# A change to a kernel

A Trainium2 kernel in raw Bass. Each change is traced through the code before it is run; then its result is given, and at the end why.

## The inputs

From the reference program:

~~~python
D_MODEL = 1024
BATCH = 1
SEQ = 256
DEPTH = 2
N_MIXERS = 2
HEAD_DIM = 64
N_HEADS = D_MODEL // HEAD_DIM
ATTN_WIDTH = N_HEADS * HEAD_DIM
ROPE_THETA = 10000.0
NORM_EPS = 1e-6
NSA_KV_HEADS = 2
NSA_GROUP = N_HEADS // NSA_KV_HEADS
NSA_KV_WIDTH = NSA_KV_HEADS * HEAD_DIM
NSA_BRANCHES = 3
CMP_LEN = 32
CMP_STRIDE = 16
CMP_HIDDEN = 256
SLC_LEN = 64
SLC_TOP = 16
WIN_LEN = 512
NSA_IN = ATTN_WIDTH + 6 * NSA_KV_WIDTH + ATTN_WIDTH + NSA_BRANCHES * N_HEADS
SLC_Q_BLOCK = 32
WIN_Q_BLOCK = 128
DIL_PATTERNS = ((128, 1), (512, 4), (2048, 16))
DIL_GROUP_HEADS = (N_HEADS - 2 * (N_HEADS // 3), N_HEADS // 3, N_HEADS // 3)
DIL_IN = 4 * ATTN_WIDTH
DIL_Q_BLOCK = 32
DEPTH_2 = 1
CONV_A_WIDTH = 512
CONV_A_K = 3
DN_HEADS = 8
DN_DK = 128
DN_DV = 128
DN_CONV_K = 5
CHUNK = 64
DN_QK = DN_HEADS * DN_DK
DN_VW = DN_HEADS * DN_DV
N_BRANCH = 2
D_FF = 2816
N_MOD = 9
EPS = 1e-6
IN_COLS = sum(SPLIT_SIZES)
SPLIT_OFFSETS = tuple(int(v) for v in np.cumsum(SPLIT_SIZES)[:-1])
def setup_inputs(seed=0):
    out = dict(first_inputs(seed))
    for name, value in second_inputs(seed + 1).items():
        if name != "x":
            out[name + "_2"] = value
    return out
def setup_inputs(seed=0):
    import zlib
    import numpy as np
    out = dict(_drawn_inputs(seed))
    spreads = {}
    factors = {'norm_g': 3.882,
     'ada_b': 3.415,
     'nsa_pe_k': 8.0,
     'nsa_pe_v': 7.076,
     'nsa_ck_w1': 3.04,
     'nsa_ck_w2': 2.987,
     'norm_ffn1_2': 5.51,
     'norm_mix_2': 2.919,
     'a_log_fwd_2': 2.958,
     'dn_norm_2': 63.535,
     'norm_ffn2_2': 21.918,
     'norm_final_2': 8.697}
    for name, (base, spread) in spreads.items():
        noise = np.random.default_rng([zlib.crc32(name.encode()), seed]).standard_normal(out[name].shape)
        drawn = base * np.exp(spread * noise) if base else spread * noise
        out[name] = jnp.asarray(drawn.astype(out[name].dtype))
    for name, factor in factors.items():
        out[name] = (out[name] * factor).astype(out[name].dtype)
    return out
~~~

## The kernel

This version passes the check below. Parts that the changes do not touch are left out, as marked.

~~~python
from contextlib import ExitStack
import numpy as np
import concourse.bass as bass
from concourse import mybir
P = 128
T = 256
TT = T // P
D = 1024
KC = D // P
NH, DH = 16, 64
G, HG = 2, 8
SCALE = DH ** -0.5
CMP_LEN, CMP_STRIDE, CMP_HIDDEN = 32, 16, 256
NCMP = (T - CMP_LEN) // CMP_STRIDE + 1
D_FF = 2816
FFN_OUTS = D_FF // 256
FC = D_FF // P
DN_HEADS, DN_D = 8, 128
CONV_A = 512
EPS = 1e-6
NEG = -1e30
FLOOR = -1e25
F32 = mybir.dt.float32
F32R = mybir.dt.float32r
ALU = mybir.AluOpType
ACT = mybir.ActivationFunctionType
AX = mybir.AxisListType.X
UNIT = 2048
RING = 3
SPLIT = 2
POOL_STAGES = ("nsa", "dil", "ffn1_up", "qkv", "ba", "ca", "ffn2_up")
DIL_MASK = ((0, 6, "window"), (6, 11, 4), (11, 16, 16))
N_LEVELS = 7
# ... lines 34 to 36 left out
    def add(name, a):
        nonlocal at
        a = np.asarray(a, np.float32).reshape(P, -1)
        parts.append(a)
        where[name] = (at, at + a.shape[1])
        at += a.shape[1]
# ... lines 43 to 74 left out
CONST_TABLE, CONST_AT = constants()
class Plan:
    def __init__(self, stages):
        self.units = []
        self.count = {"split": 0, "pe": 0, "ada": 0}
        self.outputs = {}
        self.freers = []
        self.ada_at = {}
        self.slot_total = [0] * RING
        self.arrive = []
        for kind, key, lots, freers in stages:
            first = len(self.units)
            consumer = {"ada": "ada", "pe": "pe", "gemm": "split"}[kind]
            for dmas in lots:
                slot = len(self.units) % RING
                self.slot_total[slot] += 16 * len(dmas)
                self.arrive.append(self.slot_total[slot])
                self.units.append((dmas, consumer, self.count[consumer]))
                self.count[consumer] += 1
            units = list(range(first, len(self.units)))
            if kind == "ada":
                for u in units:
                    self.ada_at[u] = key[1]
            if kind == "gemm":
                self.outputs[key] = (len(self.freers), units)
                self.freers.append(freers)
            else:
                self.outputs[key] = (None, units)
        self.rest_of = {}
        count = {"pool": 0, "dve": 0}
        for (stage, _), (_, units) in self.outputs.items():
            who = "pool" if stage in POOL_STAGES else "dve"
            for u in units:
                if self.units[u][1] == "split":
                    self.rest_of[u] = (who, count[who])
                    count[who] += 1
        self.split_units = [u for u, (_, who, _) in enumerate(self.units) if who == "split"]
    def free_count(self, eng, tt, o):
        return sum(eng in f[tt] for f in self.freers[:o + 1])
def column_units(w, width_cols, kc_total, kc=4):
    lots = []
    for k0 in range(0, kc_total, kc):
        kn = min(kc, kc_total - k0)
        dmas, at = [], 0
        for ap, c0, cn in w:
            dmas.append((ap[k0 * P:(k0 + kn) * P, c0:c0 + cn].rearrange("(k p) n -> p k n", p=P), kn, width_cols, at, cn))
            at += cn
        lots.append(dmas)
    return lots
ARENA = 22400
UP_AT = 2048
LAST_BLOCK = 2
QKV = 3 * DN_HEADS * DN_D
Z_AT = 3 * CONV_A + QKV
BA_AT = Z_AT + DN_HEADS * DN_D
GATE_W = 416
def first_stages(A):
    both = {0: ("dve", "act"), 1: ("dve", "act")}
    dve, act = {0: ("dve",), 1: ("dve",)}, {0: ("act",), 1: ("act",)}
    gated = {0: ("gated",), 1: ("gated",)}
    ada0, ada1 = A["ada_w"][0], A["ada_w"][1]
    w, o, ck, cv = A["nsa_w_in"][0], A["nsa_w_out"][0], A["nsa_ck_w1"][0], A["nsa_cv_w1"][0]
    dw, do = A["dil_w_in"][0], A["dil_w_out"][0]
    a2 = A["w_ada_2"][0]
    def ada(n):
        src = (ada0, ada1, a2)[min(n // 6, 2)]
        c = 512 * (n - 6 * min(n // 6, 2))
        return ("ada", ("ada", n), column_units([(src, c, 512)], 512, KC), None)
    def gemm(stage, j, ap, c, n, freers, kc=KC):
        return ("gemm", (stage, j), column_units([(ap, c, n)], n, kc), freers)
    s = [ada(n) for n in range(4)]
    s += [gemm("nsa", 2, w, 1024, 512, both), ada(4), gemm("nsa", 3, w, 1536, 512, both), ada(5)]
    s += [gemm("nsa", 0, w, 0, 512, both), ada(6), gemm("nsa", 1, w, 512, 512, both), ada(7)]
    s += [("pe", ("cmp", 0), column_units([(ck, 0, 256)], 256, 16, 8), None),
          ("pe", ("cmp", 1), column_units([(cv, 0, 256)], 256, 16, 8), None)]
    s += [gemm("nsa", 4, w, 2048, 512, act), ada(8), gemm("nsa", 5, w, 2560, 304, act), ada(9)]
    s += [gemm("nsa_out", j, o, 512 * j, 512, gated) for j in range(2)]
    for j in range(8):
        s.append(gemm("dil", j, dw, 512 * j, 512, dve if j < 4 else act))
        s.append(ada(10 + j))
    s += [gemm("dil_out", j, do, 512 * j, 512, gated) for j in range(2)]
    return s, ada, gemm
def second_stages(A, ada, gemm):
    dve, act = {0: ("dve",), 1: ("dve",)}, {0: ("act",), 1: ("act",)}
    gated = {0: ("gated",), 1: ("gated",)}
    s = []
    def ffn(name, up, down, adas):
        for j in range(FFN_OUTS):
            s.append(("gemm", (name + "_up", j),
                      column_units([(up, 256 * j, 256), (up, D_FF + 256 * j, 256)], 512, KC), dve))
            if j < len(adas):
                s.append(ada(adas[j]))
        for j in range(2):
            s.append(gemm(name + "_down", j, down, 512 * j, 512, gated, FC))
    ffn("ffn1", A["w_ffn1_up_2"][0], A["w_ffn1_down_2"][0], range(18, 24))
    w = A["w_in_2"][0]
    for j in range(6):
        s.append(gemm("qkv", j, w, 3 * CONV_A + 512 * j, 512, act))
    both = {0: ("dve", "act"), 1: ("dve", "act")}
    s.append(gemm("ba", 0, w, BA_AT, GATE_W, both))
    for j in range(3):
        s.append(gemm("ca", j, w, CONV_A * j, CONV_A, (act, act, dve)[j]))
    for j in range(2):
        s += [gemm("z", j, w, Z_AT + 512 * j, 512, act), ada(24 + j)]
    for j in range(4):
        s += [gemm("gate", j, w, BA_AT + GATE_W * (j + 1), GATE_W, act), ada(26 + j)]
    for j in range(2):
        s.append(gemm("a_out", j, A["w_a_out_2"][0], 512 * j, 512, dve, CONV_A // P))
    for j in range(2):
        s.append(gemm("b_out", j, A["w_b_out_2"][0], 512 * j, 512, dve))
    for j in range(2):
        s.append(gemm("mix_out", j, A["w_out_2"][0], 512 * j, 512, gated))
    ffn("ffn2", A["w_ffn2_up_2"][0], A["w_ffn2_down_2"][0], [])
    return s
def second_turns():
    t = turns("norm2", 4, "dve") + turns("ffn1_h", FFN_OUTS, "dve") + turns("norm3", 4, "dve")
    t += turns("qkv", 12) + turns("prod", 2) + turns("cab", 2, "dve") + turns("v", 4) + turns("grow", 1, "act")
    t += turns("y_b", 4, "dve") + turns("merged", 4, "dve")
    return t + turns("norm4", 4, "dve") + turns("ffn2_h", FFN_OUTS, "dve")
def turns(name, n, reader=None):
    return [(name, b, reader or ("act", "dve")[b % 2]) for b in range(n)]
def left_order(last_block):
    names = [("norm0", 4), ("nsa_o", 4), ("norm1", 4), ("dil_o", 4)]
    if last_block == 2:
        names += [("norm2", 4), ("ffn1_h", FFN_OUTS), ("norm3", 4), ("y_a", 2), ("y_b", 4), ("merged", 4),
                  ("norm4", 4), ("ffn2_h", FFN_OUTS)]
    return [(n, b) for n, k in names for b in range(k)]
class Chain:
    def __init__(self, eng, sem):
        self.eng, self.sem, self.n = eng, sem, 0
    def __call__(self, ins):
        self.mark(ins)
        self.wait()
    def mark(self, ins):
        self.n += 1
        ins.then_inc(self.sem, 1)
    def wait(self):
        self.eng.wait_ge(self.sem, self.n)
def build(nc, A, const_ap, out, last_block=2):
    ctx = ExitStack()
    with ctx:
        def sb(name, shape, dtype=F32):
            return ctx.enter_context(nc.sbuf_tensor(name, shape, dtype))
        def sem(name):
            return ctx.enter_context(nc.semaphore(name))
        const = sb("const", [P, CONST_TABLE.shape[1]])
        def C(name):
            a, b = CONST_AT[name]
            return const[:, a:b]
        ident, ones = C("ident"), C("ones")
        ring = sb("ring", [P, RING, UNIT])
        x = sb("x", [P, TT, D])
        xn = sb("xn", [P, TT, D])
        lhs_hi = sb("lhs_hi", [P, KC, T], F32R)
        lhs_lo = sb("lhs_lo", [P, KC, T], F32R)
        rows = sb("rows", [P, 3, P])
        cols = sb("cols", [P, 3, P])
        c_act = sb("c_act", [P, 2 * KC])
        ada_acc = sb("ada_acc", [P, 2, 512])
        mod_shift = sb("mod_shift", [P, 5, KC])
        mod_tmp = sb("mod_tmp", [P, 4])
        mod_scale = sb("mod_scale", [P, 5, KC])
        gate_row = sb("gate_row", [P, 2, D])
        y_gated = xn[:, 0, :].rearrange("p (t n) -> p t n", t=2)
        left_tmp = sb("left_tmp", [P, 2, 512])
        stat = sb("stat", [P, 7, 3, TT])
        arena_at = -(-nc.sbuf_base // 32) * 32
        arena = sb("arena", [P, ARENA])
        parts_at = -(-nc.sbuf_base // 32) * 32
        w_parts = sb("w_parts", [P, 2 * SPLIT * UNIT], F32R)
        w_hi = w_parts[:, 0:SPLIT * UNIT].rearrange("p (s n) -> p s n", s=SPLIT)
        w_lo = w_parts[:, SPLIT * UNIT:].rearrange("p (s n) -> p s n", s=SPLIT)
        lane_mem = nc.alloc_sbuf_tensor_at("lane_mem", [P, 2 * SPLIT * UNIT], F32, offset=parts_at)
        up_hi = nc.alloc_sbuf_tensor_at("up_hi", [P, FC, T], F32R, offset=arena_at + 4 * UP_AT)
        up_lo = nc.alloc_sbuf_tensor_at("up_lo", [P, FC, T], F32R, offset=arena_at + 4 * (UP_AT + FC * T))
        bank = [ctx.enter_context(nc.psum_tensor(f"bank{i}", [P, 512], F32))[:, :] for i in range(8)]
        class Space:
            def __init__(self, at=0, memory=None, end=ARENA):
                self.at, self.memory, self.end = at, arena if memory is None else memory, end
            def take(self, *shape):
                n = 1
                for s in shape:
                    n *= s
                assert self.at + n <= self.end, (self.at, n)
                view = self.memory[:, self.at:self.at + n]
                self.at += n
                names = "abcd"[:len(shape)]
                if len(shape) > 1:
                    view = view.rearrange(f"p ({' '.join(names)}) -> p {' '.join(names)}",
                                          **dict(zip(names, shape)))
                return view
        landed = [sem(f"landed{i}") for i in range(RING)]
        pe_units = sem("pe_units")
        hi_ready = sem("hi_ready")
        lo_ready = {e: sem("lo_ready_" + e) for e in ("dve", "pool")}
        parts_used = sem("parts_used")
        left_hi, left_lo = sem("left_hi"), sem("left_lo")
        ada_units = sem("ada_units")
        gemm_tile0 = sem("gemm_tile0")
        y_ready = [sem(f"y_ready{t}") for t in range(TT)]
        bank_free = {(e, t): sem(f"bank_free_{e}{t}") for e in ("dve", "act") for t in range(TT)}
        bank_free.update({("gated", t): y_ready[t] for t in range(TT)})
        turned = sem("turned")
        turn_read = {"dve": sem("turn_read_dve"), "act": sem("turn_read_act")}
        params_in = sem("params_in")
        x_in = sem("x_in")
        cols_done = sem("cols_done")
        cols_ready = sem("cols_ready")
        c_ready = sem("c_ready")
        ada_summed = sem("ada_summed")
        mod_ready = sem("mod_ready")
        dve_chain = sem("dve_chain")
        act_chain = sem("act_chain")
        x_ready = sem("x_ready")
        x_scaled = sem("x_scaled")
        gain_in = sem("gain_in")
        squares = sem("squares")
        mean_ready = sem("mean_ready")
        rstd_ready = sem("rstd_ready")
        xn_ready = {"dve": sem("xn_ready_dve"), "act": sem("xn_ready_act")}
        stored = sem("stored")
        stages, ada_stage, gemm_stage = first_stages(A)
        if last_block == 2:
            stages += second_stages(A, ada_stage, gemm_stage)
        plan = Plan(stages)
        TURNS = turn_order(last_block)
        TURN_AT = {(n, b): i for i, (n, b, _) in enumerate(TURNS)}
        LEFT_AT = {key: i for i, key in enumerate(left_order(last_block))}
        def turn_bank(name, b=0):
            return bank[4 + TURN_AT[name, b] % 2]
        def turn_reader(name, b=0):
            return TURNS[TURN_AT[name, b]][2]
        def turn_count(name, b):
            i = TURN_AT[name, b]
            return sum(e == TURNS[i][2] for n, _, e in TURNS[:i + 1] if n.startswith("norm") or (n, 0) not in LEFT_AT)
        ENG = {"dve": nc.vector, "act": nc.scalar, "pool": nc.gpsimd}
        streamed = {"dve": 0, "act": 0, "pool": 0}
        stream_end = {"dve": None, "act": None, "pool": None}
        chain = {}
        def await_unit(eng, u):
            eng.wait_ge(landed[u % RING], plan.arrive[u])
        def stream_to(who, last):
            eng = ENG[who]
            if stream_end[who] is not None:
                last = min(last, stream_end[who])
            while streamed[who] <= last:
                u = streamed[who]
                streamed[who] += 1
                dmas, consumer, v = plan.units[u]
                if consumer == "split":
                    n = dmas[0][1] * dmas[0][2]
                    raw, hi, lo = ring[:, u % RING, 0:n], w_hi[:, v % SPLIT, 0:n], w_lo[:, v % SPLIT, 0:n]
                    if who == "act":
                        await_unit(eng, u)
                        if v >= SPLIT:
                            eng.wait_ge(parts_used, v - SPLIT + 1)
                        eng.copy(hi, raw).then_inc(hi_ready, 1)
                    elif who == plan.rest_of[u][0]:
                        eng.wait_ge(hi_ready, v + 1)
                        eng.tensor_tensor(lo, raw, hi.bitcast(F32), ALU.subtract).then_inc(lo_ready[who], 1)
                elif consumer == "ada" and who == "dve":
                    n = plan.ada_at[u]
                    if u == plan.outputs["ada", n][1][0]:
                        ada_collect_up_to(n)
                    ada_accumulate(n, u)
        def stream_ahead(who, stage, j, more=SPLIT - 1):
            v = plan.units[plan.outputs[stage, j][1][-1]][2] + more
            stream_to(who, plan.split_units[min(v, len(plan.split_units) - 1)])
        lefts_used = set()
        def gemm(pe, stage, j, left, ready, n, kc_total=KC):
            o, units = plan.outputs[stage, j]
            first_use = ready not in lefts_used
            lefts_used.add(ready)
            k0 = 0
            for u in units:
                v = plan.units[u][2]
                kn = min(4, kc_total - k0)
                hi, lo = w_hi[:, v % SPLIT, :], w_lo[:, v % SPLIT, :]
                if first_use:
                    last = LEFT_AT[ready, (k0 + kn - 1) // 2]
                    pe.wait_ge(left_hi, last + 1)
                    pe.wait_ge(left_lo, last + 1)
                pe.wait_ge(hi_ready, v + 1)
                for tt in range(TT):
                    b = bank[2 * (o % 2) + tt][:, 0:n]
                    if k0 == 0 and o >= 2:
                        for e in plan.freers[o - 2][tt]:
                            pe.wait_ge(bank_free[e, tt], plan.free_count(e, tt, o - 2))
                    for k in range(kn):
                        x_hi, x_lo = left(k0 + k, tt)
                        w = hi[:, k * n:(k + 1) * n]
                        pe.matmul(b, x_hi, w, start=(k0 + k == 0), stop=False)
                        pe.matmul(b, x_lo, w, start=False, stop=False)
                    if tt == 0:
                        who, ordinal = plan.rest_of[u]
                        pe.wait_ge(lo_ready[who], ordinal + 1)
                    for k in range(kn):
                        x_hi, _ = left(k0 + k, tt)
                        mm = pe.matmul(b, x_hi, lo[:, k * n:(k + 1) * n], start=False, stop=(k0 + k == kc_total - 1))
                    if tt == 0 and k0 + kn == kc_total:
                        mm.then_inc(gemm_tile0, 1)
                mm.then_inc(parts_used, 1)
                k0 += kn
        def gemm_bank(stage, j, tt):
            return bank[2 * (plan.outputs[stage, j][0] % 2) + tt]
        def await_output(eng, stage, j, tt):
            o, units = plan.outputs[stage, j]
            for who in ("dve", "act"):
                if eng is ENG[who]:
                    stream_ahead(who, stage, j)
            if tt == 0:
                eng.wait_ge(gemm_tile0, o + 1)
            else:
                eng.wait_ge(parts_used, plan.units[units[-1]][2] + 1)
        def turn(pe, name, b, blocks):
            i = TURN_AT[name, b]
            if i >= 2:
                await_turns_read(pe, TURNS[i - 2][0], [TURNS[i - 2][1]])
            for src, kin, mout, col in blocks:
                mm = pe.transpose(bank[4 + i % 2][0:mout, col:col + kin], src, ident[0:kin, 0:kin])
            mm.then_inc(turned, 1)
        def await_turn(eng, name, b=0):
            eng.wait_ge(turned, TURN_AT[name, b] + 1)
        def turn_tokens(pe, name, src, banks):
            for b in banks:
                turn(pe, name, b, [(src(tt, 2 * b + h), P, P, h * T + tt * P)
                                   for h in range(2) for tt in range(TT)])
        def copy(eng, dst, src):
            return eng.tensor_copy(dst, src) if eng is nc.vector else eng.copy(dst, src)
        def read_turns(who, name, dst, banks):
            for b in banks:
                if turn_reader(name, b) == who:
                    await_turn(ENG[who], name, b)
                    copy(ENG[who], dst(b), turn_bank(name, b)).then_inc(turn_read[who], 1)
        def await_turns_read(eng, name, banks):
            if (name, 0) in LEFT_AT and not name.startswith("norm"):
                eng.wait_ge(left_lo, LEFT_AT[name, banks[-1]] + 1)
                return
            for e in ("dve", "act"):
                last = [b for b in banks if turn_reader(name, b) == e]
                if last:
                    eng.wait_ge(turn_read[e], turn_count(name, last[-1]))
        def ada_accumulate(n, u):
            dve, link = nc.vector, chain["dve"]
            units = plan.outputs["ada", n][1]
            acc = ada_acc[:, n % 2, :]
            if n >= 2 and u == units[0]:
                dve.wait_ge(ada_summed, n - 1)
            await_unit(dve, u)
            for k in range(4):
                kk = 4 * units.index(u) + k
                w = ring[:, u % RING, k * 512:(k + 1) * 512]
                c = (0 if n < 12 else KC) + kk
                s = c_act[:, c:c + 1]
                if kk == 0:
                    link(dve.tensor_scalar(acc, w, s, None, ALU.mult))
                elif k < 3:
                    link(dve.scalar_tensor_tensor(acc, w, s, acc, ALU.mult, ALU.add))
                else:
                    dve.scalar_tensor_tensor(acc, w, s, acc, ALU.mult, ALU.add).then_inc(ada_units, 1)
                    dve.wait_ge(ada_units, plan.units[u][2] + 1)
        def ada_sum(pe, n):
            _, units = plan.outputs["ada", n]
            pe.wait_ge(ada_units, plan.units[units[-1]][2] + 1)
            if n >= 1:
                pe.wait_ge(mod_ready, n)
            acc = ada_acc[:, n % 2, :]
            if n % 6 < 4:
                for c in range(4):
                    mm = pe.matmul(bank[7][:, c:c + 1], acc[:, c * P:(c + 1) * P], ones[:, 0:1],
                                   start=True, stop=True)
            else:
                for c in range(4):
                    r = 4 * n + c
                    mm = pe.matmul(bank[6][:, c * P:(c + 1) * P], ones, acc[:, c * P:(c + 1) * P],
                                   start=True, stop=False)
                    mm = pe.matmul(bank[6][:, c * P:(c + 1) * P], bias_pick(r), rows[0:120, 2, :],
                                   start=False, stop=True)
            mm.then_inc(ada_summed, 1)
        def bias_pick(r):
            return ident[0:120, r:r + 1].broadcast_to([120, P])
        collected = [0]
        def ada_collect_up_to(n):
            while collected[0] < n:
                ada_collect(collected[0])
        def ada_collect(n):
            dve, link = nc.vector, chain["dve"]
            assert collected[0] == n, n
            collected[0] += 1
            layer, part = n // 6, n % 6
            dve.wait_ge(ada_summed, n + 1)
            half = slice(4 * (part % 2), 4 * (part % 2) + 4)
            bias = cols[:, 2, 4 * n:4 * n + 4]
            if part < 2:
                dve.tensor_tensor(mod_shift[:, layer, half], bank[7][:, 0:4], bias, ALU.add).then_inc(mod_ready, 1)
            elif part < 4:
                gain = cols[:, 0, 16 + 8 * layer + half.start:16 + 8 * layer + half.stop]
                link(dve.tensor_tensor(mod_tmp[:, :], bank[7][:, 0:4], bias, ALU.add))
                dve.scalar_tensor_tensor(mod_scale[:, layer, half], mod_tmp[:, :], 1.0, gain,
                                         ALU.add, ALU.mult).then_inc(mod_ready, 1)
            else:
                row = gate_row[:, layer % 2, 512 * (part % 2):512 * (part % 2) + 512]
                half_ffn = 0.5 if layer in (2, 4) else 1.0
                dve.tensor_scalar(row, bank[6][:, :], half_ffn, None, ALU.mult).then_inc(mod_ready, 1)
        def await_x(eng, n):
            if n == 0:
                eng.wait_ge(x_in, 16)
            elif n == 2:
                eng.wait_ge(x_scaled, TT)
            else:
                eng.wait_ge(x_ready, 4 * n)
        def statistic(n):
            return n if n < 2 else n + 1
        def mean_dve(dve, i, link):
            link(dve.tensor_tensor_reduce(xn[:, 1, :], x[:, 1, :], x[:, 1, :], 1.0, 0.0, ALU.mult, ALU.add,
                                          stat[:, i, 0, 1:2]))
            dve.wait_ge(squares, i + 1)
            dve.tensor_scalar(stat[:, i, 1, :], stat[:, i, 0, :], 1.0 / D, EPS, ALU.mult,
                              ALU.add).then_inc(mean_ready, 1)
            dve.wait_ge(rstd_ready, i + 1)
        def squares_act(act, i):
            act.activation(xn[:, 0, :], x[:, 0, :], ACT.Square, accum_out=stat[:, i, 0, 0:1]).then_inc(squares, 1)
        def rstd_pool(pool, i):
            pool.wait_ge(mean_ready, i + 1)
            pool.tensor_tensor(stat[:, i, 2, :], stat[:, i, 1, :], C("minus_half").broadcast_to([P, TT]),
                               ALU.pow).then_inc(rstd_ready, 1)
        NEXT = [("nsa", 2), ("dil", 0), ("ffn1_up", 0), ("qkv", 0), ("ffn2_up", 0)]
        def norm_pool(pool, n):
            if n:
                stream_ahead("pool", *NEXT[n], -1)
            rstd_pool(pool, statistic(n))
            stream_ahead("pool", *NEXT[n], 0)
        def norm_dve(dve, n, link):
            i = statistic(n)
            if n:
                stream_ahead("dve", *NEXT[n], -1)
            await_x(dve, n)
            mean_dve(dve, i, link)
            dve.tensor_scalar(xn[:, 0, :], x[:, 0, :], stat[:, i, 2, 0:1], None, ALU.mult).then_inc(xn_ready["dve"], 1)
            if n:
                stream_ahead("dve", *NEXT[n], 0)
        def norm_act(act, n):
            i = statistic(n)
            if n:
                stream_ahead("act", *NEXT[n], -1)
            await_x(act, n)
            squares_act(act, i)
            act.wait_ge(rstd_ready, i + 1)
            act.activation(xn[:, 1, :], x[:, 1, :], ACT.Copy, scale=stat[:, i, 2, 1:2]).then_inc(xn_ready["act"], 1)
            stream_ahead("act", *NEXT[n], 0)
        def norm_pe(pe, n):
            pe.wait_ge(xn_ready["dve"], n + 1)
            pe.wait_ge(xn_ready["act"], n + 1)
            turn_tokens(pe, f"norm{n}", lambda tt, c: xn[:, tt, c * P:(c + 1) * P], range(4))
        def norm_left_dve(dve, n):
            dve.wait_ge(mod_ready, 6 * n + 4)
            name = f"norm{n}"
            for b in range(6):
                if b < 4:
                    await_turn(dve, name, b)
                    if b >= 2:
                        dve.wait_ge(left_lo, LEFT_AT[name, b - 2] + 1)
                    for h in range(2):
                        c = 2 * b + h
                        ins = dve.tensor_scalar(left_tmp[:, b % 2, h * T:(h + 1) * T],
                                                turn_bank(name, b)[:, h * T:(h + 1) * T],
                                                mod_scale[:, n, c:c + 1], mod_shift[:, n, c:c + 1], ALU.mult, ALU.add)
                    ins.then_inc(turn_read["dve"], 1)
                if 1 <= b < 5:
                    left_rest(dve, name, b - 1, left_tmp[:, (b - 1) % 2, :], lhs_pair)
        def norm_left_act(act, n):
            for b in range(4):
                act.wait_ge(turn_read["dve"], turn_count(f"norm{n}", b))
                left_round(act, left_tmp[:, b % 2, :], lhs_pair(b)[0])
        def lhs_pair(b):
            return [p[:, 2 * b:2 * b + 2, :].rearrange("p c t -> p (c t)") for p in (lhs_hi, lhs_lo)]
        def left_round(act, src, hi):
            act.copy(hi, src).then_inc(left_hi, 1)
        def left_rest(dve, name, b, src, pair):
            hi, lo = pair(b)
            dve.wait_ge(left_hi, LEFT_AT[name, b] + 1)
            dve.tensor_tensor(lo, src, hi.bitcast(F32), ALU.subtract).then_inc(left_lo, 1)
        def turned_left_act(act, name, banks, pair=None):
            for b in banks:
                await_turn(act, name, b)
                left_round(act, turn_bank(name, b), (pair or lhs_pair)(b)[0])
        def turned_left_dve(dve, name, banks, pair=None):
            for b in banks:
                await_turn(dve, name, b)
                left_rest(dve, name, b, turn_bank(name, b), pair or lhs_pair)
        def from_lhs(k, tt):
            return lhs_hi[:, k, tt * P:(tt + 1) * P], lhs_lo[:, k, tt * P:(tt + 1) * P]
        def residual_dve(dve, layer, stage):
            for j in range(2):
                for tt in range(TT):
                    await_output(dve, stage, j, tt)
                    step = 2 * layer + j
                    if step >= 1:
                        dve.wait_ge(x_ready, 2 * step + tt - 1)
                    dve.wait_ge(mod_ready, 6 * layer + 5 + j)
                    dve.tensor_tensor(y_gated[:, tt, :], gemm_bank(stage, j, tt)[:, :],
                                      gate_row[:, layer % 2, 512 * j:512 * (j + 1)], ALU.mult).then_inc(y_ready[tt], 1)
        def residual_pool(pool, layer):
            for j in range(2):
                for tt in range(TT):
                    pool.wait_ge(y_ready[tt], 2 * layer + j + 1)
                    xs = x[:, tt, 512 * j:512 * (j + 1)]
                    pool.tensor_tensor(xs, xs, y_gated[:, tt, :], ALU.add).then_inc(x_ready, 1)
# ... lines 583 to 612 left out
        class Attention:
# ... lines 614 to 632 left out
            def pe(self, pe):
                n = len(self.items)
                for i in range(n + 3):
# ... lines 636 to 642 left out
                    if 2 <= i < n + 2:
# ... lines 644 to 647 left out
                        for b in range(3):
                            mm = pe.transpose(bank[2 + j % 2][:, b * P:(b + 1) * P],
                                              self.probs[:, j % 2, b * P:(b + 1) * P], ident)
                        mm.then_inc(self.probs_turned, 1)
                    if i >= 3:
                        j = i - 3
# ... lines 654 to 660 left out
                        pe.matmul(o0[:, c:c + DH], pT[:, 0:P], v(0), start=True, stop=True)
                        pe.matmul(o1[:, c:c + DH], pT[:, P:2 * P], v(0), start=True, stop=False)
                        pe.matmul(o1[:, c:c + DH], pT[:, 2 * P:3 * P], v(1), start=False,
                                  stop=True).then_inc(self.pv_done, 1)
            def dve(self, dve, link, weigh):
# ... lines 666 to 684 left out
            def copy_turned(self, eng, j):
                eng.wait_ge(self.probs_turned, j + 1)
                if j >= 2:
                    eng.wait_ge(self.pv_done, j - 1)
                copy(eng, self.probsT[:, j % 2, :], bank[2 + j % 2][:, 0:3 * P]).then_inc(self.probsT_ready[j % 2], 1)
# ... lines 690 to 703 left out
            def reciprocal(self, dve, g, link):
                dve.wait_ge(self.exp_done, 8 * g + 8)
                link(dve.reciprocal(self.rden[:, g, :, :],
                                    self.den[:, 8 * g:8 * g + 8, :].rearrange("p h t -> p t h")))
        def head_rows(h):
            return slice(DH * (h % 2), DH * (h % 2) + DH)
        def nsa_item(kT, v, g, h):
            hh = HG * g + h
            return (lambda tt: qrT[head_rows(hh), hh // 2, tt * P:(tt + 1) * P],
                    lambda: kT[head_rows(hh), g, :], C("mask_causal"),
                    lambda kt: v[:, kt, g, :])
# ... lines 715 to 725 left out
        ROPES = [("nsa", 2), ("nsa", 3), ("nsa", 0), ("nsa", 1), ("dil", 0), ("dil", 1), ("dil", 2), ("dil", 3)]
# ... lines 727 to 745 left out
        def rope_add(pool, key, dst, heads):
            r = ROPES.index(key)
            o = plan.outputs[key][0]
            stream_ahead("pool", *key)
            for tt in range(TT):
                pool.wait_ge(bank_free["dve", tt], plan.free_count("dve", tt, o))
                n = heads * DH
                a = rope_a[:, r % 2, tt, 0:n].rearrange("p (h d) -> p h d", d=DH)
                b = rope_b[:, r % 2, tt, 0:n].rearrange("p (h d) -> p h d", d=DH)
                for d in dst(tt)[:-1]:
                    pool.tensor_tensor(d, a, b, ALU.add)
                pool.tensor_tensor(dst(tt)[-1], a, b, ALU.add).then_inc(rope_done, 1)
# ... lines 758 to 871 left out
        def await_rotation(act, j, tt):
            act.wait_ge(bank_free["dve", tt], plan.free_count("dve", tt, plan.outputs["nsa", j][0]))
# ... lines 874 to 946 left out
        def nsa_pe(pe):
            def project(j, n=512):
                gemm(pe, "nsa", j, from_lhs, "norm0", n)
# ... lines 950 to 967 left out
            for kv in range(2):
# ... lines 969 to 971 left out
                for u, unit in enumerate(plan.outputs["cmp", kv][1]):
                    await_unit(pe, unit)
                    for k in range(8):
                        j = 8 * u + k
                        mm = pe.matmul(bank[6 + kv][0:G * NCMP, 0:CMP_HIDDEN],
                                       blocks[:, kv, j, :, :].rearrange("p g n -> p (g n)"),
                                       ring[:, unit % RING, k * 256:(k + 1) * 256], start=(j == 0), stop=(j == 15))
                    mm.then_inc(pe_units, 1)
            project(4)
            n = G * NCMP
# ... lines 982 to 989 left out
            for g in range(G):
                for c in range(2):
                    mm = pe.matmul(bank[7][0:HG * NCMP, 256 + g * DH:256 + (g + 1) * DH],
                                   hid_rep[:, c, g, :, :].rearrange("p h n -> p (h n)"), w2v[:, c, :],
                                   start=(c == 0), stop=(c == 1))
            mm.then_inc(cmp_kv_done, 1)
            pe.wait_ge(cmp_kv_read, 1)
            ada_sum(pe, 8)
# ... lines 998 to 1007 left out
            for tt in range(TT):
                for h in range(NH):
                    g = h // HG
                    at = (tt * HG + h // 2) * NCMP
                    mm = pe.matmul(bank[6 + h % 2][:, at:at + NCMP],
                                   qpT[head_rows(h), h // 2, tt * P:(tt + 1) * P],
                                   k_cmpT[head_rows(h), g * NCMP:(g + 1) * NCMP], start=True, stop=True)
            mm.then_inc(cmp_scored, 1)
            pe.wait_ge(cmp_exp, 1)
            turn(pe, "pc", 0, [(p_cmp[:, tt, HG * g:HG * g + HG, :].rearrange("p h n -> p (h n)"), P, HG * NCMP,
# ... lines 1018 to 1045 left out
        def dil_mask(h):
            kind = [m for a, b, m in DIL_MASK if a <= h < b][0]
            return C(f"mask_{kind}")
        def dil_item(h):
            return (lambda tt: dil_qT[head_rows(h), h // 2, tt * P:(tt + 1) * P],
                    lambda: dil_kT[head_rows(h), h // 2, :], dil_mask(h), lambda kt: dil_v[:, kt, h, :])
# ... lines 1052 to 1063 left out
            def weigh(grp):
                dil_att.reciprocal(dve, grp, link)
                dve.wait_ge(dil_att.pv_done, 8 * grp + 8)
                for tt in range(TT):
                    ins = dve.tensor_tensor(dil_o[:, tt, 8 * grp:8 * grp + 8, :],
                                            bank[4 + 2 * (grp % 2) + tt].rearrange("p (h d) -> p h d", d=DH),
                                            dil_att.rden[:, grp, tt, :].rearrange("p (h o) -> p h o", o=1).broadcast_to(
                                                [P, HG, DH]), ALU.mult)
                ins.then_inc(dil_att.pv_read, 1)
# ... lines 1073 to 1120 left out
        def dil_pool(pool):
            for j, d in enumerate((dil_q, dil_q, dil_k, dil_k)):
                rope_add(pool, ("dil", j), lambda tt: [d[:, tt, 8 * (j % 2):8 * (j % 2) + 8, :]], 8)
            stream_ahead("pool", "dil", 7, 0)
            residual_pool(pool, 1)
# ... lines 1126 to 1149 left out
        def up_pair(b):
            return [u[:, 2 * b:2 * b + 2, :].rearrange("p c t -> p (c t)") for u in (up_hi, up_lo)]
        FFN_AT = {"ffn1": 0, "ffn2": 1}
# ... lines 1153 to 1169 left out
        def ffn_act(act, name):
            for j in range(FFN_OUTS + 1):
                if j < FFN_OUTS:
                    for tt in range(TT):
                        await_output(act, name + "_up", j, tt)
                        act.activation(up_a[:, j % 2, tt, :], gemm_bank(name + "_up", j, tt)[:, 0:256],
                                       ACT.Silu).then_inc(silu_done, 1)
                if j >= 1:
                    turned_left_act(act, name + "_h", [j - 1], up_pair)
        def ffn_pe(pe, name, norm, adas=()):
# ... lines 1180 to 1190 left out
            for j in range(2):
                gemm(pe, name + "_down", j, lambda k, tt: [u[:, k, tt * P:(tt + 1) * P] for u in (up_hi, up_lo)],
                     name + "_h", 512, kc_total=FC)
        mix = Space(0)
        qkT = mix.take(2 * DN_HEADS, T)
# ... lines 1196 to 1226 left out
        def y_a_pair(b):
            return [y[:, 2 * b:2 * b + 2, :].rearrange("p c t -> p (c t)") for y in (y_a_hi, y_a_lo)]
        def y_a_chunks(b):
            return acc_a[:, 2 * b:2 * b + 2, :].rearrange("p c t -> p (c t)")
# ... lines 1231 to 1241 left out
        def padded_out(b):
            return padded[:, b % 2, :, 2:T + 2]
# ... lines 1244 to 1260 left out
        def qkv_silu(act, b):
            act.wait_ge(conv_done, b + 1)
            dst = qkT[:, 2 * b:2 * b + 2, :] if b < 8 else vT[:, 2 * b - 16:2 * b - 14, :]
            act.activation(dst, conv_acc[:, b % 2, :, :], ACT.Silu).then_inc(qkv_ready, 1)
        def copy_padded(who, b):
            if turn_reader("qkv", b) == who:
                eng = ENG[who]
                await_turn(eng, "qkv", b)
                if b >= 2:
                    eng.wait_ge(conv_done, b - 1)
                copy(eng, padded_out(b), turn_bank("qkv", b).rearrange("p (h t) -> p h t", h=2)).then_inc(turn_read[who], 1)
# ... lines 1272 to 1384 left out
        def read_rows(who):
            if turn_reader("grow") == who:
                await_turn(ENG[who], "grow")
                copy(ENG[who], g_rows[0:16, :], turn_bank("grow")[0:16, 0:T]).then_inc(turn_read[who], 1)
# ... lines 1389 to 1462 left out
        def copy_or_silu_act(act, b):
            copy_padded("act", b)
            qkv_silu(act, b)
# ... lines 1466 to 1489 left out
        def mix_pe(pe):
            def qkv_turns(j):
                o = plan.outputs["qkv", j][0]
                for tt in range(TT):
                    pe.wait_ge(bank_free["act", tt], plan.free_count("act", tt, o))
                for b in (2 * j, 2 * j + 1):
                    turn(pe, "qkv", b, [(tok[:, j % 2, tt, (2 * (b % 2) + h) * P:(2 * (b % 2) + h + 1) * P], P, P,
                                         h * T + tt * P) for h in range(2) for tt in range(TT)])
# ... lines 1498 to 1513 left out
            for p in range(8):
                pe.wait_ge(sq_ready, p + 1)
                for h in range(2):
                    c = 2 * p + h
                    for tt in range(TT):
                        col = (c // 8) * 16 + tt * 8 + c % 8
                        mm = pe.matmul(bank[7][:, col:col + 1], sq[:, p % 2, h, tt * P:(tt + 1) * P], ones[:, 0:1],
                                       start=True, stop=True)
                mm.then_inc(qk_summed_pair, 1)
            o = plan.outputs["ca", 2][0]
            for tt in range(TT):
# ... lines 1525 to 1544 left out
            for j in range(2):
                gemm(pe, "a_out", j, lambda k, tt: [y[:, k, tt * P:(tt + 1) * P] for y in (y_a_hi, y_a_lo)], "y_a", 512,
                     kc_total=CONV_A // P)
            delta_pe(pe)
            turn_tokens(pe, "y_b", lambda tt, c: y_b[:, tt, c, :], range(4))
# ... lines 1550 to 1556 left out
        LV = N_LEVELS - 1
        FAR = (2, 2)
        class Lane:
            def __init__(self, n, space):
# ... lines 1561 to 1572 left out
                self.o = space.take(TT, P)
        lanes = [Lane(0, Space(0, lane_mem[:, :], 2 * SPLIT * UNIT)), Lane(1, Space(mix.at))]
        PAIRS = DN_HEADS // 2
        d_names = ["products", "shifted", "decay", "system", "first", "first_turned", "first_x", "lx", "lx_copied",
# ... lines 1577 to 1579 left out
        def at_level(h, s):
            return (h // 2) * 2 * LV + 2 * (s - 1) + h % 2 + 1
        def masked_level(h, s):
            return (h // 2) * 2 * (LV + 1) + 2 * s + h % 2 + 1
        def delta_pe(pe):
# ... lines 1585 to 1590 left out
            for pair in range(PAIRS):
                heads = (2 * pair, 2 * pair + 1)
                for h in heads:
# ... lines 1594 to 1601 left out
                    for i, (jt, it) in enumerate(((0, 0), (1, 1), (0, 1), (1, 0))):
                        pe.matmul(b[0][:, i * P:(i + 1) * P], kT[:, jt * P:(jt + 1) * P], kT[:, it * P:(it + 1) * P],
                                  start=True, stop=True)
                        mm = pe.matmul(b[1][:, i * P:(i + 1) * P], kT[:, jt * P:(jt + 1) * P],
                                       qT[:, it * P:(it + 1) * P], start=True, stop=True)
                    mm.then_inc(d["products"], 1)
                for h in heads:
                    L = lanes[h % 2]
                    pe.wait_ge(d["first"], h + 1)
                    for m in range(4):
                        mm = pe.transpose(L.bank[0][:, m * P:(m + 1) * P], L.Y[:, m, :], ident)
                    mm.then_inc(d["first_turned"], 1)
                for s in range(1, LV + 1):
                    for h in heads:
                        L = lanes[h % 2]
# ... lines 1617 to 1621 left out
                        for m in range(4):
                            mm = pe.matmul(L.bank[0][:, m * P:(m + 1) * P], L.level[:, s % 2, m, :], L.X[:, m, :],
                                           start=True, stop=True)
                        mm.then_inc(d["lx"], 1)
                    for h in heads:
                        L = lanes[h % 2]
                        pe.wait_ge(d["lx_copied"], at_level(h, s))
                        for m in range(4):
                            if s < LV:
                                pe.matmul(L.bank[1][:, m * P:(m + 1) * P], L.Y[:, m, :], L.LX[:, m, :],
                                          start=True, stop=True)
                            mm = pe.matmul(L.bank[2][:, m * P:(m + 1) * P], L.LX[:, m, :], L.Y[:, m, :],
                                           start=True, stop=True)
                        mm.then_inc(d["stepped"], 1)
                for h in heads:
                    L = lanes[h % 2]
# ... lines 1638 to 1641 left out
                for h in heads:
                    L = lanes[h % 2]
# ... lines 1644 to 1647 left out
                for h in heads:
                    L = lanes[h % 2]
# ... lines 1650 to 1653 left out
                for h in heads:
                    L = lanes[h % 2]
                    pe.wait_ge(d["u_far"], h + 1)
                    for tt, terms in enumerate((((0, 0, 0), (1, 0, 2), (1, 2, 3)), ((0, 1, 1), (0, 2, 0), (1, 1, 3)))):
                        for i, (dr, blk, m) in enumerate(terms):
                            mm = pe.matmul(L.bank[1][:, tt * P:(tt + 1) * P], L.mix[:, dr, blk, :], L.u[:, m, :],
                                           start=(i == 0), stop=(i == 2))
                    mm.then_inc(d["o"], 1)
            pe.wait_ge(d["y"], 2 * DN_HEADS)
        def delta_dve(dve, link):
# ... lines 1664 to 1666 left out
            for pair in range(PAIRS):
                heads = (2 * pair, 2 * pair + 1)
                for h in heads:
                    L = lanes[h % 2]
# ... lines 1671 to 1677 left out
                for h in heads:
                    L = lanes[h % 2]
# ... lines 1680 to 1694 left out
                for h in heads:
                    L = lanes[h % 2]
# ... lines 1697 to 1699 left out
                for s in range(1, LV + 1):
                    for h in heads:
                        L = lanes[h % 2]
# ... lines 1703 to 1712 left out
                for h in heads:
                    L = lanes[h % 2]
# ... lines 1715 to 1718 left out
                for h in heads:
                    L = lanes[h % 2]
# ... lines 1721 to 1724 left out
                for h in heads:
                    L = lanes[h % 2]
# ... lines 1727 to 1730 left out
                for h in heads:
                    L = lanes[h % 2]
# ... lines 1733 to 1737 left out
                for h in heads:
                    L = lanes[h % 2]
                    dve.wait_ge(d["squared"], h + 1)
                    dve.tensor_scalar(y_ms[:, h, :], y_ss[:, h, :], 1.0 / DN_D, EPS, ALU.mult, ALU.add).then_inc(d["mean"], 1)
                for h in heads:
                    L = lanes[h % 2]
# ... lines 1744 to 1747 left out
        def delta_act(act):
            for pair in range(PAIRS):
                heads = (2 * pair, 2 * pair + 1)
                for h in heads:
                    L = lanes[h % 2]
# ... lines 1753 to 1762 left out
                for h in heads:
                    L = lanes[h % 2]
                    act.wait_ge(d["first_turned"], h + 1)
                    act.copy(L.X.rearrange("p m i -> p (m i)"), L.bank[0][:, :]).then_inc(d["first_x"], 1)
                for s in range(1, LV + 1):
                    for h in heads:
                        L = lanes[h % 2]
                        act.wait_ge(d["lx"], at_level(h, s))
                        act.copy(L.LX.rearrange("p m i -> p (m i)"), L.bank[0][:, :]).then_inc(d["lx_copied"], 1)
                for h in heads:
                    L = lanes[h % 2]
# ... lines 1774 to 1777 left out
        def delta_pool(pool):
            for pair in range(PAIRS):
                heads = (2 * pair, 2 * pair + 1)
                for s in range(LV + 1):
                    for h in heads:
                        L = lanes[h % 2]
# ... lines 1784 to 1798 left out
        def second_dve(dve, link):
            norm_dve(dve, 2, link)
            norm_left_dve(dve, 2)
            ffn_dve(dve, "ffn1", 2, range(18, 24))
            norm_dve(dve, 3, link)
            norm_left_dve(dve, 3)
            mix_dve(dve, link)
            norm_dve(dve, 4, link)
            norm_left_dve(dve, 4)
            ffn_dve(dve, "ffn2", 4)
# ... lines 1809 to 1824 left out
        def second_pool(pool):
            norm_pool(pool, 2)
            stream_ahead("pool", "ffn1_up", FFN_OUTS - 1, 0)
            residual_pool(pool, 2)
            norm_pool(pool, 3)
            stream_ahead("pool", "ca", 2, 0)
            mix_pool(pool)
            norm_pool(pool, 4)
            stream_ahead("pool", "ffn2_up", FFN_OUTS - 1, 0)
            residual_pool(pool, 4)
        def second_pe(pe):
            norm_pe(pe, 2)
            ffn_pe(pe, "ffn1", "norm2", range(18, 24))
            norm_pe(pe, 3)
            mix_pe(pe)
            norm_pe(pe, 4)
            ffn_pe(pe, "ffn2", "norm4")
        first_gain = dil_z[:, 0, :]
        last_gain = gate_row[:, 1, :]
        def final_dve(dve, i, layer, gain, gains, dst, link):
            dve.wait_ge(x_ready, 4 * layer)
            mean_dve(dve, i, link)
            dve.wait_ge(gain_in, 16 * gains)
            for tt in range(TT):
                dve.scalar_tensor_tensor(dst[:, tt, :], x[:, tt, :], stat[:, i, 2, tt:tt + 1], gain,
                                         ALU.mult, ALU.mult).then_inc(x_scaled, 1)
        def final_act(act, i, layer):
            act.wait_ge(x_ready, 4 * layer)
            squares_act(act, i)
        block = ctx.enter_context(nc.Block())
        @block.sync
        def _(sp):
            view = "(t p) d -> p t d"
            for u, (dmas, consumer, _) in enumerate(plan.units):
                if u >= RING:
                    _, who, ordinal = plan.units[u - RING]
                    if who == "split":
                        engine, ordinal = plan.rest_of[u - RING]
                        sp.wait_ge(lo_ready[engine], ordinal + 1)
                    else:
                        sp.wait_ge({"pe": pe_units, "ada": ada_units}[who], ordinal + 1)
                for src, kn, width, at, cn in dmas:
                    dst = ring[:, u % RING, 0:kn * width].rearrange("p (k n) -> p k n", k=kn)[:, :, at:at + cn]
# ... lines 1868 to 1903 left out
        def _(pool):
            norm_pool(pool, 0)
            nsa_pool(pool)
            norm_pool(pool, 1)
            dil_pool(pool)
            rstd_pool(pool, 2)
            if last_block == 2:
                second_pool(pool)
                rstd_pool(pool, 6)
# ... lines 1913 to 1951 left out
def param_rows(A):
    def r(ap):
        return ap.rearrange("(r c) -> r c", c=P)
    return [(r(A["c"][0]), 8), (r(A["c_2"][0]), 8), (r(A["norm_g"][0]), 8), (r(A["norm_g"][1]), 8),
            (r(A["norm_ffn1_2"][0]), 8), (r(A["norm_mix_2"][0]), 8), (r(A["norm_ffn2_2"][0]), 8),
            (A["nsa_pe_k"][0].rearrange("(r a) d -> r (a d)", a=2), 16),
            (A["nsa_pe_v"][0].rearrange("(r a) d -> r (a d)", a=2), 16),
            (A["conv_a_2"][0].rearrange("k (r c) -> (k r) c", c=P), 12)]
def turn_order(last_block):
    t = turns("norm0", 4, "dve") + turns("kc", 1, "dve") + turns("vc", 1, "act") + turns("ks", 1, "dve")
    t += turns("kw", 1, "act") + turns("hid", 1, "dve") + turns("qp", 4) + turns("qr", 4) + turns("pc", 1, "act")
    t += turns("nsa_o", 4, "dve") + turns("norm1", 4, "dve") + turns("dil_q", 4) + turns("dil_k", 4)
    t += turns("dil_o", 4, "dve")
    return t + second_turns() if last_block == 2 else t
_INS = ["x", "c", "norm_g", "ada_w", "ada_b", "nsa_w_in", "nsa_pe_k", "nsa_pe_v", "nsa_ck_w1", "nsa_ck_w2",
# ... lines 1967 to 1970 left out
def kernel(**inputs):
# ... lines 1972 to 1974 left out
    from concourse.bass_utils import run_bass_kernel_spmd as _run
    nc = _bacc.Bacc("TRN2", target_bir_lowering=False, num_devices=1)
    arrays, aps = {}, {}
    for name in _INS:
        a = _np.ascontiguousarray(inputs[name])
        arrays[f"in_{name}"] = a
        aps[name] = nc.dram_tensor(f"in_{name}", a.shape, _mybir.dt.float32, kind="ExternalInput").ap()
    arrays["const_table"] = CONST_TABLE
    const_ap = nc.dram_tensor("const_table", CONST_TABLE.shape, _mybir.dt.float32, kind="ExternalInput").ap()
    out = nc.dram_tensor("out", (1, T, D), _mybir.dt.float32, kind="ExternalOutput").ap()
# ... lines 1985 to 1988 left out
~~~

## The check

Each version is built for the chip and then run in the instruction-level simulator with its race detector on. The run must end, and the outputs must be finite and agree with the reference within bounds. A version can fail by a data race, a semaphore race, a deadlock, NaN or inf, wrong values, a read of memory that it has not written, or a refusal by the build. The simulator fills memory that was never written with NaN and refuses most reads of bytes that still belong to an earlier tile.

## Change 1, to the kernel above

~~~diff
--- before.py
+++ after.py
@@ -267,6 +267,7 @@
         pe_units = sem("pe_units")
         hi_ready = sem("hi_ready")
         lo_ready = {e: sem("lo_ready_" + e) for e in ("dve", "pool")}
+        hi_used = sem("hi_used")
         parts_used = sem("parts_used")
         left_hi, left_lo = sem("left_hi"), sem("left_lo")
         ada_units = sem("ada_units")
@@ -327,10 +328,12 @@
                     if who == "act":
                         await_unit(eng, u)
                         if v >= SPLIT:
-                            eng.wait_ge(parts_used, v - SPLIT + 1)
+                            eng.wait_ge(hi_used, v - SPLIT + 1)
                         eng.copy(hi, raw).then_inc(hi_ready, 1)
                     elif who == plan.rest_of[u][0]:
                         eng.wait_ge(hi_ready, v + 1)
+                        if v >= SPLIT:
+                            eng.wait_ge(parts_used, v - SPLIT + 1)
                         eng.tensor_tensor(lo, raw, hi.bitcast(F32), ALU.subtract).then_inc(lo_ready[who], 1)
                 elif consumer == "ada" and who == "dve":
                     n = plan.ada_at[u]
@@ -364,13 +367,15 @@
                         x_hi, x_lo = left(k0 + k, tt)
                         w = hi[:, k * n:(k + 1) * n]
                         pe.matmul(b, x_hi, w, start=(k0 + k == 0), stop=False)
-                        pe.matmul(b, x_lo, w, start=False, stop=False)
-                    if tt == 0:
-                        who, ordinal = plan.rest_of[u]
-                        pe.wait_ge(lo_ready[who], ordinal + 1)
+                        mm = pe.matmul(b, x_lo, w, start=False, stop=False)
+                mm.then_inc(hi_used, 1)
+                who, ordinal = plan.rest_of[u]
+                pe.wait_ge(lo_ready[who], ordinal + 1)
+                for tt in range(TT):
                     for k in range(kn):
                         x_hi, _ = left(k0 + k, tt)
-                        mm = pe.matmul(b, x_hi, lo[:, k * n:(k + 1) * n], start=False, stop=(k0 + k == kc_total - 1))
+                        mm = pe.matmul(bank[2 * (o % 2) + tt][:, 0:n], x_hi, lo[:, k * n:(k + 1) * n],
+                                       start=False, stop=(k0 + k == kc_total - 1))
                     if tt == 0 and k0 + kn == kc_total:
                         mm.then_inc(gemm_tile0, 1)
                 mm.then_inc(parts_used, 1)
~~~

### Trace

1. Hunks, in order.
 - Semaphores: a new one, `hi_used`.
 - `stream_to`, act branch: before `eng.copy(hi, raw)` the wait on `parts_used` becomes one on `hi_used`, with the same number `v - SPLIT + 1`. Touches slot `v % 2` of `w_hi`.
 - `stream_to`, remainder branch: a wait on `parts_used >= v - SPLIT + 1` is added before the subtract. Touches slot `v % 2` of `w_lo`, read of `w_hi` and the ring.
 - `gemm`: for each unit the hi matmuls of both token tiles run first, then `mm.then_inc(hi_used, 1)`, then the `lo_ready` wait, then the lo matmuls of both tiles. Touches banks `2*(o%2)+tt`, `gemm_tile0`, `parts_used`.

2. Semaphore budget and counts. One more semaphore joins a printed list; the total with the left-out names cannot be formed. `hi_used` rises once per unit, on the last matmul of tt=1, by PE alone, in order v = 0, 1, 2... Matmuls complete in program order according to the Trainium skill's TensorE page, so `hi_used >= v-1` means that the hi matmuls of units 0..v-2 are done. No second incrementer exists, so no mixed wait arises.

3. PSUM accumulation. Does running tt=0 hi, tt=1 hi, tt=0 lo, tt=1 lo break a group? The two tiles lie in banks `2*(o%2)` and `2*(o%2)+1`. The start flag is set only at `k0 + k == 0`, once per bank, and the zero region of a starting matmul is its own bank (PSUM page). Every lo matmul has `start=False` and follows its bank's start. `stop` lands on the last lo matmul of each bank. The `bank_free` waits remain ahead of the first hi matmul for each tt. `bank[2 * (o % 2) + tt][:, 0:n]` is the same view as `b`. The groups are intact.

4. Output signalling. `gemm_tile0` is still attached to the tt=0 last lo matmul of the last unit; `parts_used` to the tt=1 last lo matmul. Both readers in `await_output` still see finished banks.

5. `w_lo` reuse. Subtract v writes slot `v % 2`, last read by the lo matmuls of v-2. The new wait asks `parts_used >= v-1`, which covers units 0..v-2. Example v=2: `parts_used >= 1`, unit 0 done. Closed by the added wait in the remainder branch.

6. Deadlock. Can the added wait hold DVE or Pool for something they must themselves provide? Subtract v needs lo matmuls of v-2, which need `lo_ready` for v-2, earlier in plan order. Previously the same condition came through `hi_ready`, since ACT's copy of v waited for `parts_used >= v-1`. The new wait is therefore no stronger than the old chain. No new cycle shows.

7. `w_hi` reuse. ACT's copy of unit v+2 overwrites slot `v % 2`. Who reads that slot for unit v? Two readers: the PE hi matmuls, and the subtract `eng.tensor_tensor(lo, raw, hi.bitcast(F32), ALU.subtract)` on DVE or Pool. Before, `parts_used >= v+1` covered both, because PE's lo matmuls waited for `lo_ready` of v. Now ACT waits for `hi_used >= v+1`, and that increment stands before `pe.wait_ge(lo_ready[who], ordinal + 1)`. The subtract of v is not covered by this wait. Does anything else order it?

8. Candidate: the ring. ACT also does `await_unit(eng, u)`. The SP queue loads unit u only after unit u-3 is consumed (`u >= RING`), in order. If v is at ring unit u and v+2 at u+3 or later, landing implies `lo_ready` of u. With ada units between gemms this holds: units 0..7 are ada 0..3, nsa 2 is 8, 9 (v0, 1), ada 4 is 10, 11, nsa 3 is 12, 13 (v2, 3). For v2 at 12, landing means units up to 9 were consumed, v0 at 8 included. Those early trips are safe.

9. Middle trip: consecutive split units. nsa_out has v12..15 at units 36..39. v14 at 38 lands once unit 35 (ada) is consumed; unit 36 is not required. The ring does not order subtract 12 with copy 14. At this stage `first_use` makes PE wait for `left_lo`, a DVE increment, before the hi matmuls; whether DVE issues subtract 12 before that increment is in `nsa_dve`, left out. So this trip is not decided on the printed lines.

10. A trip without that doubt: qkv, six gemms in a row with no ada, 12 consecutive split units, remainder on Pool ("qkv" is in `POOL_STAGES`). Name them q0..q11, at ring units r..r+11. q2 at r+2 lands after r-1 is consumed; q0 at r is not needed. A later one, q5 at r+5, needs up to r+2, whereas its slot's previous reader is q3 at r+3. Pool's subtract of q3 waits for `hi_ready` of q3 and `parts_used` through q1; PE's hi matmuls of q3 wait for the same `hi_ready` and follow the lo matmuls of q2, hence `lo_ready` of q2, not q3. So PE can raise `hi_used` for q3 while Pool is still reading hi of q3. Only the first gemm on the lefts of norm3 waits for `left_lo` (`first_use`), ahead of q3, so `left_lo` carries nothing from Pool's subtract of q3. `bank_free` for qkv is ACT's increment on outputs two back, likewise without the subtract of q3.

11. Does ACT's own program order help? A qkv bank read by ACT waits for `gemm_tile0` (tt=0) or for `parts_used` of that gemm's last unit (tt=1). With `more=SPLIT - 1` = 1, `await_output` for gemm j streams ACT through the first unit of j+1 before waiting on j. For j=1 (q2, q3) it copies q4 before waiting for gemm 1's result; q4 overwrites slot of q2. Only `hi_used` through q2 and landing (up to r+1 consumed) stand in front. Subtract q2 is unordered. `mix_act` is left out, but the `stream_ahead` inside `await_output` is printed.

12. The same in ffn1_down: `column_units` with 22 chunks gives 6 units per output, 12 consecutive, remainder on DVE. `norm_act` streams ACT through them with `stream_ahead("act", *NEXT[3], -1)`, each copy behind `hi_used` and its landing. In the second output, no `left_lo` wait remains (`lefts_used`). DVE's subtract of a middle unit and ACT's copy two units on share the slot and no edge.

13. Size of the window. Pool takes about 4.5 µs for a two-input op of 2048 fp32 elements by the GPSIMD page, and starts together with PE's 16 hi matmuls per unit, so a real overlap is plausible as well as an unordered pair. A lost interleaving would give a wrong remainder, hence wrong weights.

14. Weighing. PSUM groups, `w_lo`, signals and progress hold. The fault is the write of `w_hi` slot `v % 2` by ACT against the subtract's read of the previous occupant, ordered only when ada or cmp units stand between. It is missing on every schedule for runs of consecutive split units; wrong values would be secondary. The forecast is that the race detector reports a data race on `w_parts`.

Verdict before the run: it fails with a data race (chance of passing: 4 in 100).

### Result

The version failed with a data race.

~~~text
RaceCondition: Single-core race (core 0)
WRITE(w_parts) without proper synchronization with prior op READ(w_parts) which is DVE instruction #385, but this WRITE is only synchronized with DVE instructions through #384.
Prior Instruction I-3107 : DVE TensorTensor wait:S[parts_used]>=13 out=[dt.float32r@w_parts_set+4096:[[8192, 128], [1, 2048]]] in=[dt.float32@ring_set+4096:[[6144, 128], [1, 2048]], dt.float32@w_parts_set:[[8192, 128], [1, 2048]]] op=AluOpType.subtract  update:S[lo_ready_dve]++1
Current Instruction I-844 : ACT TensorCopy wait:S[hi_used]>=15 out=[dt.float32r@w_parts_set:[[8192, 128], [1, 2048]]] in=[dt.float32@ring_set+2048:[[6144, 128], [1, 2048]]]  update:S[hi_ready]++1
~~~

## Trying a fix

Step 7's fault, on step 9's nsa_out run: DVE's subtract is v=14 (`parts_used` >= 13, ring slot 2), ACT's copy is v=16 (`hi_used` >= 15, unit 40), both on `w_hi` slot 0. ACT must also await `lo_ready` of v - SPLIT, on whichever engine takes that remainder.

~~~diff
--- before.py
+++ after.py
@@ -330,4 +330,6 @@
                         if v >= SPLIT:
                             eng.wait_ge(hi_used, v - SPLIT + 1)
+                            engine, ordinal = plan.rest_of[plan.split_units[v - SPLIT]]
+                            eng.wait_ge(lo_ready[engine], ordinal + 1)
                         eng.copy(hi, raw).then_inc(hi_ready, 1)
                     elif who == plan.rest_of[u][0]:
~~~

`hi_used` covers PE's reads of the slot and `lo_ready` the subtract's, so both readers precede ACT's copy; for v=16 the new wait is `lo_ready_dve` >= 3. Each semaphore has one incrementing engine. No new cycle is expected, since the old `parts_used` wait already implied this `lo_ready`. The remaining risk is a left-out handover of `w_parts` to `lane_mem` that relied on the stronger wait; that looks small. Chance of passing: 91 in 100.

The patched version passed the check.

The run confirms the direct order of subtract v - SPLIT before ACT's copy and shows no second fault; it was not run on a chip. The patch cures the fault and adds no more order than the slot's second reader needs. What it gives up is ACT copying ahead of that subtract; the copy may still precede the lo matmuls. The pass also answers the forecast's doubt about the left-out handover of `w_parts`, as far as the check sees.

## Why change 1 failed

A slot may be overwritten only when every reader of its last occupant is done, and a semaphore proves only what stands before its increment. The code and the message decide this; the Trainium skill's overview adds that engines are ordered only by semaphores. Before the change PE raised `parts_used` after lo matmuls that had waited for `lo_ready`, so one wait covered both readers. A chip can be harmed: a delayed subtract would read v 16's `hi` and write a wrong remainder.

The trace in hindsight. Step 7 decided it, and its closing question is answered by the run: nothing else ordered the subtract at this place.

Step 9 rests on the left-out `nsa_dve` and stops at v 15; the run of split units goes on to `dil` 0, v 16 and 17. For 14 against 16 the message settles it, and the printed lines agree with it: if both `nsa_out` calls of `gemm`, which are left out, name the same `ready`, the second is not a first use, and its `bank_free` wait is on `act`.

Step 14 is too wide: "missing on every schedule for runs of consecutive split units". In this run ACT copies v 14 and 15 before 16, and the detector did not object to 12/14 or 13/15; likely `left_lo` orders them.

Step 10 errs in saying that `bank_free` for `qkv` is ACT's increment. For `qkv` 0 and 1, and so for the output that holds q3, the outputs two back are the `gated` `ffn1_down`, whose semaphore is `y_ready`, raised by DVE. That wait does not carry Pool's subtract of q3 either.

The failing run stopped at the pair of v 14 and 16, before the `qkv` and `ffn1_down` pairs of steps 11 and 12. The wait in the patched version stands in the shared act branch of `stream_to`, so it covers those too.

To carry over. When a buffer's release semaphore is moved earlier, list every engine that reads the buffer and check, for each of them, that the new increment still follows its reads or that the writer is ordered after them by another wait, as in the patch. Check reuse distances across stage boundaries, where a ring of another depth may stop supplying the missing order.
